# A change to a kernel

A Trainium2 kernel in raw Bass. Each change is traced through the code before it is run; then its result is given, and at the end why.

## The inputs

From the reference program:

~~~python
D_MODEL = 1024
BATCH = 1
SEQ = 512
DEPTH = 2
GRID_W = 64
CTX_LEN = 256
ATTN_HEADS = 4
ATTN_HEAD_DIM = 64
ATTN_V_DIM = 2 * ATTN_HEAD_DIM
ATTN_WIDTH = ATTN_HEADS * ATTN_V_DIM
QK_WIDTH = ATTN_HEADS * 2 * ATTN_HEAD_DIM
POOL_WINDOWS = (2, 4, 8, 16)
POOL_WIDTH = D_MODEL // 4
POOL_GROUP = POOL_WIDTH // len(POOL_WINDOWS)
CONV_WIDTH = D_MODEL // 4
CONV_KERNEL = 31
CONV_PAD = CONV_KERNEL // 2
MIX_WIDTH = ATTN_WIDTH + POOL_WIDTH + CONV_WIDTH
IN_WIDTH = 2 * QK_WIDTH + ATTN_WIDTH + POOL_WIDTH + 2 * CONV_WIDTH
SPLITS = (QK_WIDTH, 2 * QK_WIDTH, 2 * QK_WIDTH + ATTN_WIDTH,
          2 * QK_WIDTH + ATTN_WIDTH + POOL_WIDTH,
          2 * QK_WIDTH + ATTN_WIDTH + POOL_WIDTH + CONV_WIDTH)
FFN_HIDDEN = ((8 * D_MODEL + 3 * 256 - 1) // (3 * 256)) * 256
ROPE_THETA = 10000.0
EPS = 1e-6
BLOCK_Q = 128
DEPTH_2 = 1
V_HEAD_DIM = 128
QK_NOPE_DIM = 128
QK_ROPE_DIM = 64
Q_LORA_RANK = 256
KV_LORA_RANK = 256
MLA_HEADS = D_MODEL // (2 * V_HEAD_DIM)
def setup_inputs(seed=0):
    out = dict(first_inputs(seed))
    for name, value in second_inputs(seed + 1).items():
        if name != "x":
            out[name + "_2"] = value
    return out
def setup_inputs(seed=0):
    import zlib
    import numpy as np
    out = dict(_drawn_inputs(seed))
    spreads = {}
    factors = {'b_mod': 3.061,
     'norm1_g': 8.0,
     'q_norm_g': 8.0,
     'k_norm_g': 8.0,
     'lambda_q1': 6.71,
     'lambda_k1': 8.0,
     'lambda_q2': 27.064,
     'lambda_k2': 2.846,
     'subln_g': 46.277,
     'pool_scale': 8.0,
     'conv_dw_b': 64.0,
     'conv_ln_g': 64.0,
     'conv_ln_b': 64.0,
     'norm2_g': 6.446,
     'ctx_2': 6.376,
     'c_ctx_2': 2.701,
     'b_mod_2': 2.929,
     'g_norm_mix_2': 4.187,
     'g_norm_ffn_2': 16.298,
     'g_q_norm_2': 24.841,
     'w_uq_2': 3.503,
     'g_kv_norm_2': 24.499,
     'lb_fwd_2': 8.0,
     'lb_bwd_2': 8.0,
     'g_hgrn_norm_2': 44.445}
    for name, (base, spread) in spreads.items():
        noise = np.random.default_rng([zlib.crc32(name.encode()), seed]).standard_normal(out[name].shape)
        drawn = base * np.exp(spread * noise) if base else spread * noise
        out[name] = __import__('jax').numpy.asarray(drawn.astype(out[name].dtype))
    for name, factor in factors.items():
        out[name] = (out[name] * factor).astype(out[name].dtype)
    return out
~~~

## The kernel

This version passes the check below. Parts that the changes do not touch are left out, as marked.

~~~python
import math
from contextlib import ExitStack
import numpy as np
import concourse.bass as bass
from concourse import mybir
F32 = mybir.dt.float32
F32R = mybir.dt.float32r
I32 = mybir.dt.int32
ALU = mybir.AluOpType
ACT = mybir.ActivationFunctionType
AXX = mybir.AxisListType.X
P = 128
D = 1024
KD = D // P
LAT, CTX = 512, 256
TOK = LAT + CTX
# ... lines 17 to 22 left out
PAD = TAPS // 2
# ... lines 24 to 26 left out
POOL_LAT, POOL_CTX = WPAD, 3 * WPAD + LAT
CONV_W = PAD + LAT + PAD + CTX + PAD
CONV_LAT, CONV_CTX = PAD, 2 * PAD + LAT
HID = 2816
GROUPS = (6, 6, 6, 4)
MODN = 6 * D // 256
# ... lines 33 to 40 left out
C_ID, C_ONE, C_BLK, C_SWA, C_SWB, C_MF, C_MB, C_INVI, C_INVE, C_EPS, C_N = (
# ... lines 42 to 78 left out
def program(nc, a, out, layers=3):
    n_in = (10, 10, 14)
    base_in, base_out, base_ffn = [], [], []
# ... lines 82 to 89 left out
    parts = [[(0, LAT), (LAT, CTX)] if t == TOK else [(0, LAT)] for t in tok_all]
    units = []
    for l in range(3):
# ... lines 93 to 97 left out
        units.append(us)
    unit_base = [0, len(units[0]), len(units[0]) + len(units[1])]
    comps = (2, 2, 1)
# ... lines 101 to 120 stand in the diff
    w_out = [a["w_out"][0], a["w_out"][1], a["w_out_2"][0]]
    w_gate = [a["w_ffn_in"][0][:, 0:HID], a["w_ffn_in"][1][:, 0:HID], a["w_gate_2"][0]]
    w_up = [a["w_ffn_in"][0][:, HID:2 * HID], a["w_ffn_in"][1][:, HID:2 * HID], a["w_up_2"][0]]
# ... lines 124 to 138 left out
    def in_width(l, b):
        return sum(w for _, w in in_pieces(l, b))
    ctx = ExitStack()
    with ctx:
        def sb(name, shape, dt=F32, scope=ctx):
            return scope.enter_context(nc.sbuf_tensor(name, shape, dt))
        def sem(name):
            return ctx.enter_context(nc.semaphore(name))
        const = sb("const", [P, C_N])
        rot = sb("rot", [P, 2, TOK])
        col_a = sb("col_a", [P, A_ROWS])
        col_b = sb("col_b", [P, P])
        col_c = sb("col_c", [64, 8])
        cond = sb("cond", [P, 2, KD, 2])
        lam = sb("lam", [P, 2])
        lam_exp = sb("lam_exp", [P, 4])
        lam_prod = sb("lam_prod", [64, 4])
# ... lines 156 to 163 stand in the diff
        w_hi = sb("w_hi", [P, 2, 2048], F32R)
        w_lo = sb("w_lo", [P, 2, 2048], F32R)
        pool_wt = sb("pool_wt", [P, 2, P])
        mod_w = sb("mod_w", [P, 2, 2048])
# ... lines 168 to 177 left out
        h_hi = sb("h_hi", [P, KD, TOK], F32R)
# ... lines 179 to 194 left out
        h_lo = sb("h_lo", [P, KD, TOK], F32R)
# ... lines 196 to 210 left out
            v_nat = sb("v_nat", [P, TOK // P, 512], F32, s)
# ... lines 212 to 233 left out
        v_l = v_h
# ... lines 235 to 244 left out
        ps = ctx.enter_context(nc.psum_tensor("ps", [P, 4096], F32))
        ident = const[:, C_ID:C_ID + P]
        ones = const[:, C_ONE:C_ONE + P]
        eps = const[:, C_EPS:C_EPS + 1]
        const_in, vec_in, x_in_done, rot_in = sem("const_in"), sem("vec_in"), sem("x_in_done"), sem("rot_in")
        vec_t, cols_ready, cond_ready = sem("vec_t"), sem("cols_ready"), sem("cond_ready")
        lam_mul, lam_sum, lam_e = sem("lam_mul"), sem("lam_sum"), sem("lam_e")
# ... lines 252 to 258 stand in the diff
        n_sq, n_ss, n_std, n_xg, n_hi, n_h = (sem("n_sq"), sem("n_ss"), sem("n_std"), sem("n_xg"), sem("n_hi"),
                                              sem("n_h"))
        conv_sg = sem("conv_sg")
        p_sq, p_qg, p_ps, p_std, p_done = sem("p_sq"), sem("p_qg"), sem("p_ps"), sem("p_std"), sem("p_done")
        at_s, at_max, at_exp, at_a = sem("at_s"), sem("at_max"), sem("at_exp"), sem("at_a")
        at_t, at_copied, at_pv, at_saved = sem("at_t"), sem("at_copied"), sem("at_pv"), sem("at_saved")
        pad_ready, pool_ready = sem("pad_ready"), sem("pool_ready")
        m_sq, m_ss, m_std, m_o, m_hi, m_lo = (sem("m_sq"), sem("m_ss"), sem("m_std"), sem("m_o"), sem("m_hi"),
                                              sem("m_lo"))
# ... lines 268 to 281 left out
        act_step, dve_step, pool_step = sem("act_step"), sem("dve_step"), sem("pool_step")
        o_t, o_copied, stored = sem("o_t"), sem("o_copied"), sem("stored")
        block = ctx.enter_context(nc.Block())
        def ffn_blocks(l):
            b, g0 = base_ffn[l], 0
            for g in GROUPS:
# ... lines 288 to 293 stand in the diff
        q_scale = 1.0 / math.sqrt(192)
        @block.sync
        def _(sp):
            sp.dma_start(const[:, :], a["const"]).then_inc(const_in, 16)
# ... lines 298 to 309 left out
            for name, r in (("q_norm_g", B_QG), ("k_norm_g", B_KG)):
                for half in range(2):
                    sp.dma_start(vec_b[r:r + 2, 64 * half:64 * half + 64], a[name]).then_inc(vec_in, 16)
            for i, name in enumerate(("lambda_q1", "lambda_k1", "lambda_q2", "lambda_k2")):
                sp.dma_start(vec_c[2 * i:2 * i + 2, :], a[name]).then_inc(vec_in, 16)
            sp.dma_start(x_in[:, 0:4, :], a["x"][0].rearrange("(t p) d -> p t d", p=P)).then_inc(x_in_done, 16)
            sp.dma_start(x_in[:, 4:6, :], a["ctx"][0].rearrange("(t p) d -> p t d", p=P)).then_inc(x_in_done, 16)
            def load_mod(m):
# ... lines 318 to 324 stand in the diff
                sp.dma_start(mod_bias[0:1, i % 2, :], b_mod[l][cols].rearrange("(o n) -> o n", o=1)
                             ).then_inc(mod_landed[i % 2], 16)
            def load_in(l, b):
                n = base_in[l] + b
                s = n % 2
                if n >= 2:
                    sp.wait_ge(lo_ready, n - 1)
                w = in_width(l, b)
                to = raw[:, s, 0:KD * w].rearrange("p (k n) -> p k n", n=w)
                pieces = in_pieces(l, b)
                at = 0
                for first, width in pieces:
                    src = w_in[l][:, first:first + width].rearrange("(k p) n -> p k n", p=P)
                    if len(pieces) == 2:
                        sp.dma_start(to[:, :, at:at + width], src).then_inc(w_landed[s], 16)
                    else:
                        sp.dma_start(to[:, 0:4, :], src[:, 0:4, :]).then_inc(w_landed[s], 16)
                        sp.dma_start(to[:, 4:8, :], src[:, 4:8, :]).then_inc(w_landed[s], 16)
                    at += width
            def load_cols(n, s, weights, cols, k):
                sp.wait_ge(lo_ready, n - 1)
                to = raw[:, s, 0:k * 256].rearrange("p (k n) -> p k n", n=256)
# ... lines 347 to 352 stand in the diff
            for l in range(layers):
# ... lines 354 to 361 stand in the diff
                    else:
                        sp.wait_ge(pw_ps, 2 * l)
                    for g in range(4):
                        half = 64 * (g % 2)
# ... lines 366 to 372 stand in the diff
                    for k in range(2):
                        src = a["w_uq_2"][0][k * P:(k + 1) * P, :].rearrange("p (h n) -> p h n", h=HEADS)
                        sp.dma_start(w_uq[:, k, 0:512].rearrange("p (h n) -> p h n", h=HEADS), src[:, :, 0:P]).then_inc(uq_in, 16)
                        sp.dma_start(w_uq[:, k, 512:768].rearrange("p (h n) -> p h n", h=HEADS), src[:, :, P:192]
                                     ).then_inc(uq_in, 16)
                        sp.dma_start(w_ukv[:, k, :], a["w_ukv_2"][0][k * P:(k + 1) * P, :]).then_inc(uq_in, 16)
# ... lines 379 to 384 stand in the diff
                            sp.wait_ge(lo_ready, i * 2 + (b_up + s - 1))
                            to = raw[:, s, :].rearrange("p (k n) -> p k n", n=256)
                            cols = bass.ds(i * 256 + (g0 + s) * P, P)
                            for half, weights in ((0, w_gate[l]), (128, w_up[l])):
# ... lines 389 to 394 stand in the diff
                                      bass.ds(i * 512 + 256 * s, 256), g)
            for t in range(4):
                sp.wait_ge(o_copied, 2 * t + 2)
                sp.dma_start(out[0, t * P:(t + 1) * P, :], y_out[:, t, :]).then_inc(stored, 16)
            sp.wait_ge(stored, 64)
# ... lines 400 to 406 stand in the diff
                if u >= 1:
                    pe.wait_ge(at_copied, unit_base[l] + u)
                for k in range(us[u]["nk"] // P):
                    ins = pe.transpose(ps[:, 2048 + P * k:2048 + P * k + P], probs[:, u % 2, 0, P * k:P * k + P], ident)
                ins.then_inc(at_t, 1)
            def times_v(u):
                if not us[u]["last"]:
                    return
                j, nk = pv_number(l, u), us[u]["nk"] // P
                pe.wait_ge(at_copied, unit_base[l] + u + 1)
                if j > pv_base[l]:
                    pe.wait_ge(at_saved, j)
                gw = us[u]["gw"]
                for k in range(nk):
                    ins = pe.matmul(ps[:, 3072:3072 + gw], values(us[u]["k0"] // P + k, us[u]["h"]), probs_t[:, k, 0:gw],
                                    start=(k == 0), stop=(k == nk - 1))
                ins.then_inc(at_pv, 1)
            for u, v in enumerate(us):
                for c in range(nc_):
                    if u >= 1:
                        pe.wait_ge(at_exp, comp_base[l] + nc_ * (u - 1) + c + 1)
                    pieces = [(0, 256)] if v["nk"] == CTX else [(0, 512), (512, 256)]
                    terms = scores(v, c)
                    for k0, kw in pieces:
                        for j, (q, keys) in enumerate(terms):
# ... lines 432 to 446 stand in the diff
        def attention_act(act, l, output):
            us, nc_ = units[l], comps[l]
# ... lines 449 to 470 left out
                    save(u - 2)
# ... lines 472 to 478 stand in the diff
                e0, sm = probs[:, u % 2, 0, 0:nk], small[:, u % 2, :]
                dve.wait_ge(at_exp, comp_base[l] + nc_ * (u + 1))
                link(dve.reciprocal(sm[:, 4:4 + nc_], sm[:, 2:2 + nc_]))
                if nc_ == 2:
                    e1 = probs[:, u % 2, 1, 0:nk]
                    link(dve.tensor_scalar(e1, e1, sm[:, 5:6], lam[:, l:l + 1], ALU.mult, ALU.mult))
                    ins = dve.scalar_tensor_tensor(e0, e0, sm[:, 4:5], e1, ALU.mult, ALU.subtract)
                else:
                    ins = dve.tensor_scalar(e0, e0, sm[:, 4:5], None, ALU.mult)
                ins.then_inc(at_a, 1)
            done = 0
            for u, v in enumerate(us):
                for c in range(nc_):
# ... lines 492 to 500 stand in the diff
                        background(j)
# ... lines 502 to 509 stand in the diff
        def block_floats(n):
            for l in range(3):
                if n < base_out[l]:
# ... lines 513 to 523 left out
        def spans(width):
            return [(0, LAT), (LAT, CTX)] if width == TOK else [(0, LAT)]
        ORDER = [list(range(NCH_LAT, NCH)) + list(range(NCH_LAT)),
                 list(range(NCH - 1, NCH_LAT - 1, -1)) + list(range(NCH_LAT - 1, -1, -1))]
        STATE = [5, 6, 7, 0, 1, 2, 3, 4, 5, 6, 7]
        def state_at(c):
            return 1024 * (c % 2) + P * (c // 2)
        def last_layer_pe(pe, products, products_nat, block_ready):
# ... lines 532 to 610 left out
            for h in range(HEADS):
# ... lines 612 to 615 left out
                for k in range(2):
                    for t0, tw in spans(TOK):
                        at = 1024 * h + t0
# ... lines 619 to 621 left out
            for t in range(TOK // P):
                pe.wait_ge(l_taken, 7 + t)
                for k in range(2):
                    cols = w_ukv[:, k, :].rearrange("p (h n) -> p h n", n=256)[:, :, P:256]
# ... lines 626 to 628 left out
            pe.wait_ge(l_taken, 16)
            def scores(u, c):
# ... lines 631 to 637 stand in the diff
                    pe.wait_ge(m_std, 8 + h - 1)
                pe.matmul(ps[:, 1024 * (h % 2):1024 * (h % 2) + LAT], ones, mix_sq[:, h % 2, :], start=True, stop=True
                          ).then_inc(m_ss, 1)
        def last_layer_act(act, next_hi, split_hi):
            act.wait_ge(lb_diff, 1)
            act.activation(lb[:, :, 0, :], lb[:, :, 1, :], ACT.Sigmoid).then_inc(lb_ready, 1)
            for b in range(14):
                n = base_in[2] + b
                next_hi(n)
                at = 2048 * (n % 2)
# ... lines 648 to 723 left out
        def last_layer_dve(dve, link):
# ... lines 725 to 749 left out
            for h in range(HEADS):
                for d in range(2):
# ... lines 752 to 781 left out
                    for j, c in enumerate(ORDER[d][:-1]):
# ... lines 783 to 786 left out
                        else:
                            frm = g_state[:, P * STATE[j - 1]:P * STATE[j - 1] + P]
# ... lines 789 to 804 left out
            dve.tensor_tensor(kpe[:, :], kpe[:, :], l_tmp[:, 0:TOK], ALU.add).then_inc(l_norm, 1)
            for j in range(2):
                dve.wait_ge(l_up, 7 + j)
                dve.wait_ge(l_norm, 4)
                link(dve.tensor_tensor(l_tmp[:, 0:LAT], ps[:, 2048 + 1024 * j:2048 + 1024 * j + LAT], rot[:, 1, 0:LAT], ALU.mult))
                link(dve.tensor_tensor(q_rope[:, j, :], q_rope[:, j, :], rot[:, 0, 0:LAT], ALU.mult))
# ... lines 811 to 817 stand in the diff
                                  ).then_inc(m_lo, 1)
            for h in range(HEADS):
                dve.wait_ge(m_std, 8 + h + 1)
                link(dve.reciprocal(mix_root[:, h % 2, :], mix_root[:, h % 2, :]))
                dve.scalar_tensor_tensor(hq[:, h, :], hq[:, h, :], col_a[:, A_GHN:A_GHN + 1], mix_root[:, h % 2, :],
                                         ALU.mult, ALU.mult).then_inc(m_o, 1)
# ... lines 824 to 833 left out
        def _(pool):
# ... lines 835 to 838 left out
            steps = [0]
            def link(ins):
# ... lines 841 to 846 stand in the diff
                    split_lo(base_in[l] + b, b, block_floats(base_in[l] + b))
                if l < 2:
                    if l == 0:
                        pool.wait_ge(xt_done, XT_STEPS)
                    else:
                        pool.wait_ge(gemm_done, base_in[l])
# ... lines 853 to 895 left out
        def _(act):
# ... lines 897 to 930 left out
            for l in range(layers):
# ... lines 932 to 946 left out
                else:
                    for b in range(10):
                        n = base_in[l] + b
# ... lines 950 to 955 stand in the diff
                                                     ACT.Copy)
                            ins.then_inc(psum_free[n % 2], 1)
                        if b >= 8:
                            act.activation(conv_acc[:, b - 8, 0:T], ps[:, bank + 1024:bank + 1024 + T], ACT.Sigmoid
                                           ).then_inc(conv_sg, 1)
# ... lines 961 to 1048 left out
        def _(dve):
            steps = [0]
            def link(ins):
                steps[0] += 1
                ins.then_inc(dve_step, 1)
                dve.wait_ge(dve_step, steps[0])
            def mod_step(m, before):
# ... lines 1056 to 1062 stand in the diff
                                    ps[:, 3840:3844].rearrange("p (e c) -> p e c", c=2)).then_inc(mod_saved, 1)
                if m:
                    dve.tensor_copy(mod_row[:, mod_at[m] % 2, :], ps[0:2, 3584:3840]).then_inc(mod_copied, 1)
            def mod_list(ms):
                for m, before in zip(ms + [None], [None] + ms):
                    mod_step(m, before)
            def norm(ni, gain, mods_needed):
                T = norm_tokens(ni)
                l, which = ni // 2, ni % 2
                if ni < 6:
                    dve.wait_ge(mod_saved, mods_needed)
                    link(dve.scalar_tensor_tensor(gscale[:, :, :], modc[:, l % 2, 24 * which + 8:24 * which + 16, :], 1.0,
                                                  col_a[:, gain:gain + KD].unsqueeze(2).to_broadcast([P, KD, 2]),
                                                  ALU.add, ALU.mult))
                dve.wait_ge(n_std, ni + 1)
                link(dve.reciprocal(rstd[:, 0:T], rstd[:, 0:T]))
                def low(m):
                    dve.wait_ge(n_hi, KD * ni + m + 1)
# ... lines 1081 to 1096 left out
                    if m >= 1:
                        low(m - 1)
# ... lines 1099 to 1104 stand in the diff
                    for c, (t0, tw) in enumerate(sp_):
                        xt = x[:, bass.ds(pair * 4 + (2 * s + t), 1), t0:t0 + tw].squeeze(1)
                        gate = modc_flat[:, bass.ds(pair * 8 + (96 * (l % 2) + 2 * (chunk + 2 * s + t) + c), 1)]
                        at = 2048 * s + 1024 * t + t0
                        ins = dve.scalar_tensor_tensor(xt, ps[:, at:at + tw], gate, xt, ALU.mult, ALU.add)
                ins.then_inc(psum_free[s], 1)
# ... lines 1111 to 1128 left out
            dve.wait_ge(lam_e, 1)
            for l in range(2):
# ... lines 1131 to 1136 stand in the diff
                    for s in range(4):
                        tt, half = s // 2, s % 2
# ... lines 1139 to 1141 left out
                                        ).then_inc(x_ready, 1)
                norm(2 * l, (A_N1, A_N1 + 8, A_GM)[l], (8, 48, 72)[l])
# ... lines 1144 to 1153 stand in the diff
                        elif b < 8:
                            dve.wait_ge(pad_ready, 2 * l + 2)
                            for t0, tw in parts[l]:
                                at = POOL_CTX if t0 else POOL_LAT
                                ins = dve.tensor_copy(u_pool[:, b - 6, at:at + tw], ps[:, bank + t0:bank + t0 + tw])
                        else:
                            dve.wait_ge(pad_ready, 2 * l + 3)
                            dve.wait_ge(conv_sg, 2 * l + b - 7)
                            for t0, tw in parts[l]:
                                at = CONV_CTX if t0 else CONV_LAT
                                ins = dve.tensor_tensor(u_conv[:, b - 8, at:at + tw], ps[:, bank + t0:bank + t0 + tw],
                                                        conv_acc[:, b - 8, t0:t0 + tw], ALU.mult)
                        ins.then_inc(psum_free[n % 2], 1)
# ... lines 1167 to 1193 left out
                    width = CONV_W - 2 * PAD if l == 0 else LAT
                    def conv_tap(j):
                        k, t = j // 2, j % 2
                        w = col_b[:, 62 * l + 2 * k + t:62 * l + 2 * k + t + 1]
                        frm, acc = u_conv[:, t, k:k + width], conv_acc[:, t, 0:width]
# ... lines 1199 to 1201 left out
                        else:
                            dve.wait_ge(c_acc, 2 * TAPS * l + j - 1)
                            ins = dve.scalar_tensor_tensor(acc, frm, w, acc, ALU.mult, ALU.add)
# ... lines 1205 to 1211 stand in the diff
                            for t0, tw in parts[l]:
                                at = POOL_CTX if t0 else POOL_LAT
# ... lines 1214 to 1246 left out
                    for t in range(2):
# ... lines 1248 to 1262 stand in the diff
                            tile = bass.ds(i * 2 + s, 1)
# ... lines 1264 to 1271 left out
        def _(pe):
            def mod_step(m, before):
                if before:
                    pe.wait_ge(mod_copied, mod_at[before] + 1)
                    for e in range(2):
                        ins = pe.matmul(ps[:, 3840 + 2 * e:3842 + 2 * e], mod_row[:, mod_at[before] % 2, P * e:P * e + P],
                                        ident[0:2, 0:2], start=True, stop=True)
                    if not m:
                        ins.then_inc(mod_cols, 1)
                if m:
                    l, j = m
                    i = mod_at[m]
                    if i and not before:
                        pe.wait_ge(mod_saved, i)
                    pe.wait_ge(mod_landed[i % 2], 32 * (i // 2 + 1))
                    for k in range(KD):
                        pe.matmul(ps[0:2, 3584:3840], cond[:, l // 2, k, :], mod_w[:, i % 2, 256 * k:256 * k + 256],
                                  start=(k == 0), stop=False)
                    pe.matmul(ps[0:2, 3584:3840], ones[0:1, 0:2], mod_bias[0:1, i % 2, :], start=False, stop=True
                              ).then_inc(mod_sum, 1)
# ... lines 1292 to 1294 left out
            def norm(ni, next_block):
                pe.wait_ge(psum_free[0], next_block // 2) if next_block else None
                T = norm_tokens(ni)
                for m in range(KD):
                    pe.wait_ge(n_sq, KD * ni + m + 1)
# ... lines 1300 to 1308 stand in the diff
                    m = cols.stop - cols.start
                    for k in range(k_tiles):
                        if t == 0 and k_ready:
                            k_ready(k)
                        for j, (w, v) in enumerate(((wh, hi), (wh, lo), (wl, hi))):
                            for t0, tw in sp_:
# ... lines 1315 to 1322 stand in the diff
                    for k in range(KD):
# ... lines 1324 to 1329 stand in the diff
                if used is not None:
                    pe.wait_ge(psum_free[s], used)
# ... lines 1332 to 1349 left out
            for l in range(layers):
# ... lines 1351 to 1364 left out
                else:
                    for b in range(10):
                        n = base_in[l] + b
# ... lines 1368 to 1376 stand in the diff
                        w = T if i < 4 else TOK
# ... lines 1378 to 1388 left out
                    pe.wait_ge(p_done, 8 * l + 8)
# ... lines 1390 to 1396 stand in the diff
                        return ins
                    for h in range(HEADS):
# ... lines 1399 to 1401 left out
                        over(ones, lambda t0, tw: qk[:, 4 + h % 2, t0:t0 + tw], 1024 * (h % 2)).then_inc(m_ss, 1)
# ... lines 1403 to 1416 left out
                    pe.wait_ge(m_lo, 8 * l + 5)
                    for t in range(2):
                        pe.wait_ge(c_sq, 2 * l + t + 1)
                        ins = over(ones, lambda t0, tw: qk[:, 4 + t, t0:t0 + tw], 2048, t == 0, t == 1)
# ... lines 1421 to 1440 stand in the diff
                            block_ready(n, s, i + b_down // 2)
                            products(s, g, 256, parts[l], hid_hi, hid_lo,
                                     (lambda k: pe.wait_ge(f_lo, f_base(l, g0) + k + 1)) if s == 0 else None)
# ... lines 1444 to 1448 left out
            for t in range(8):
                if t >= 2:
                    pe.wait_ge(o_copied, t - 1)
                for k in range(4):
                    at = 1024 + 512 * (t % 2) + P * k
# ... lines 1454 to 1476 left out
~~~

## The check

Each version is built for the chip and then run in the instruction-level simulator with its race detector on. The run must end, and the outputs must be finite and agree with the reference within bounds. A version can fail by a data race, a semaphore race, a deadlock, NaN or inf, wrong values, a read of memory that it has not written, or a refusal by the build. The simulator fills memory that was never written with NaN and refuses most reads of bytes that still belong to an earlier tile.

## Change 1, to the kernel above

~~~diff
--- before.py
+++ after.py
@@ -101,20 +101,29 @@
     comp_base = [0, 2 * unit_base[1], 2 * unit_base[2]]
     pv_base = [0, 8, 12]
     mods_first = [(0, j) for j in range(8)]
-    mods_in = [[(0, j) for j in range(8, MODN)] + [(1, j) for j in range(MODN)], [(2, j) for j in range(MODN)], []]
-    if layers == 1:
-        mods_in[0] = mods_in[0][:16]
-    if layers == 2:
-        mods_in[1] = []
-    mod_at = {}
-    for m in mods_first + mods_in[0] + mods_in[1]:
-        mod_at[m] = len(mod_at)
-    mod_lists = [ms[-1] for ms in [mods_first] + mods_in if ms]
-    def unit_mods(l, u):
-        steps = list(zip(mods_in[l] + [None], [None] + mods_in[l])) if mods_in[l] else []
-        k = len(units[l])
-        mine = steps[u * len(steps) // k:(u + 1) * len(steps) // k]
-        return mine[:1], mine[1:]
+    mods_with = {}
+    todo = [(0, j) for j in range(8, MODN)]
+    for b, k in ((1, 2), (2, 2), (3, 2), (4, 2), (5, 2), (6, 1), (7, 1), (8, 2), (9, 2)):
+        mods_with[base_in[0] + b], todo = todo[:k], todo[k:]
+    if layers > 1:
+        for b in range(4):
+            mods_with[base_out[0] + b] = [(1, 2 * b), (1, 2 * b + 1)]
+    todo = [(2, j) for j in range(8)] if layers > 2 else []
+    for b, k in ((1, 1), (2, 2), (3, 2), (4, 2), (5, 1)):
+        mods_with[base_in[1] + b], todo = todo[:k], todo[k:]
+    straight = [(n, m) for n, ms in sorted(mods_with.items()) for m in ms]
+    mod_order = mods_first + [m for n, m in straight if n < base_ffn[0]]
+    mod_order += [(1, j) for j in range(8, MODN)] if layers > 1 else []
+    mod_order += [m for n, m in straight if n >= base_ffn[0]]
+    mod_order += [(2, j) for j in range(8, MODN)] if layers > 2 else []
+    mod_at = {m: i for i, m in enumerate(mod_order)}
+    def mod_both(m):
+        return m[0] == 0 or m[1] < 8
+    mod_block = {m: n for n, m in straight}
+    mod_ops = [0]
+    for m in mod_order:
+        mod_ops.append(mod_ops[-1] + (0 if m in mods_first else 2 * KD if mod_both(m) else KD))
+    FFN_MODS = {0: 8, GROUPS[0]: 8 + GROUPS[0], HID // P - GROUPS[3]: MODN - GROUPS[3]}
     w_mod = [a["w_mod"][0], a["w_mod"][1], a["w_mod_2"][0]]
     b_mod = [a["b_mod"][0], a["b_mod"][1], a["b_mod_2"][0]]
     w_in = [a["w_in"][0], a["w_in"][1], a["w_in_2"][0]]
@@ -156,8 +165,9 @@
         gsub = sb("gsub", [P, 2])
         modc = sb("modc", [P, 2, 48, 2])
         gscale = sb("gscale", [P, KD, 2])
-        mod_row = sb("mod_row", [2, 2, 256])
-        mod_bias = sb("mod_bias", [1, 2, 256])
+        mod_bias = sb("mod_bias", [P, 2, 256])
+        mod_ctx = sb("mod_ctx", [P, 2, 256])
+        mod_row = mod_ctx[0:2, :, :]
         small = sb("small", [P, 2, 8])
         x = sb("x", [P, KD, TOK])
         raw = sb("raw", [P, 2, 2048])
@@ -252,7 +262,7 @@
         xt_done, x_ready = sem("xt_done"), sem("x_ready")
         mod_landed = [sem("mod_landed0"), sem("mod_landed1")]
         mod_sum, mod_copied, mod_cols = sem("mod_sum"), sem("mod_copied"), sem("mod_cols")
-        mod_saved, gs_ready = sem("mod_saved"), sem("gs_ready")
+        mod_saved, mod_mul, bias_clear = sem("mod_saved"), sem("mod_mul"), sem("bias_clear")
         w_landed = [sem("w_landed0"), sem("w_landed1")]
         hi_ready, lo_ready, gemm_done = sem("hi_ready"), sem("lo_ready"), sem("gemm_done")
         psum_free = [sem("psum_free0"), sem("psum_free1")]
@@ -288,6 +298,20 @@
                 yield b, b + g, g0, g
                 b += g + 4
                 g0 += g
+        def ffn_mods(l, g0):
+            return l + 1 < layers and g0 in FFN_MODS
+        def mod_part(ring, part, both):
+            if part and both:
+                return mod_ctx[:, ring, :]
+            return mod_w[:, ring, 1024 * part:1024 * part + 256]
+        MOD_AT = 1792
+        def mod_save(copy, n):
+            ms = mods_with.get(n, [])
+            if ms:
+                l, j = ms[0]
+                at = 2048 * (n % 2) + MOD_AT
+                copy(modc[:, l % 2, 2 * j:2 * (j + len(ms)), :],
+                     ps[:, at:at + 4 * len(ms)].rearrange("p (e c) -> p e c", c=2)).then_inc(mod_saved, len(ms))
         def f_base(l, g0):
             return l * (HID // P) + g0
         ED = 2 * HEADS
@@ -318,7 +342,13 @@
                 l, j = m
                 i = mod_at[m]
                 if i >= 2:
-                    sp.wait_ge(mod_sum, i - 1)
+                    before = mod_order[i - 2]
+                    if before in mods_first:
+                        sp.wait_ge(mod_sum, i - 1)
+                    elif before in mod_block:
+                        sp.wait_ge(gemm_done, mod_block[before] + 1)
+                    else:
+                        sp.wait_ge(gemm_done, base_in[before[0]])
                 cols = slice(256 * j, 256 * j + 256)
                 sp.dma_start(mod_w[:, i % 2, :].rearrange("p (k n) -> p k n", n=256),
                              w_mod[l][:, cols].rearrange("(k p) n -> p k n", p=P)).then_inc(mod_landed[i % 2], 16)
@@ -347,6 +377,7 @@
                 src = weights[:, cols].rearrange("(k p) n -> p k n", p=P)
                 sp.dma_start(to[:, 0:k // 2, :], src[:, 0:k // 2, :]).then_inc(w_landed[s], 16)
                 sp.dma_start(to[:, k // 2:k, :], src[:, k // 2:k, :]).then_inc(w_landed[s], 16)
+            sp.wait_ge(bias_clear, 1)
             for m in mods_first:
                 load_mod(m)
             sp.dma_start(rot[:, :, :], a["rot_a"]).then_inc(rot_in, 16)
@@ -354,8 +385,11 @@
                 if l == 2:
                     sp.wait_ge(gemm_done, base_in[2])
                     sp.dma_start(ctx2_in[:, :, :], a["ctx_2"][0].rearrange("(t p) d -> p t d", p=P)).then_inc(ctx2_landed, 16)
-                for b in range(n_in[l]):
-                    load_in(l, b)
+                for b in range(n_in[l] + 1):
+                    if b < n_in[l]:
+                        load_in(l, b)
+                    for m in mods_with.get(base_in[l] + b - 1, []):
+                        load_mod(m)
                 if l < 2:
                     if l == 0:
                         sp.wait_ge(pad_ready, 1)
@@ -366,7 +400,7 @@
                         sp.dma_start(pool_wt[half:half + 64, g // 2, half:half + 64], a["pool_w"][l][g]).then_inc(pw_in, 16)
                 for b in range(2):
                     load_cols(base_out[l] + b, b, w_out[l], slice(256 * b, 256 * b + 256), KD)
-                for m in mods_in[l]:
+                for m in mods_with.get(base_out[l], []):
                     load_mod(m)
                 if l == 2:
                     sp.wait_ge(g_o, ED)
@@ -379,6 +413,9 @@
                     sp.dma_start(rot[:, :, :], a["rot_b"]).then_inc(rot_in, 16)
                 for b in range(2, 4):
                     load_cols(base_out[l] + b, b % 2, w_out[l], slice(256 * b, 256 * b + 256), KD)
+                for b in range(1, 4):
+                    for m in mods_with.get(base_out[l] + b, []):
+                        load_mod(m)
                 for b_up, b_down, g0, g in ffn_blocks(l):
                     with sp.Fori(0, g // 2) as i:
                         for s in range(2):
@@ -389,6 +426,15 @@
                                 sp.dma_start(to[:, :, half:half + 128],
                                              weights[:, cols].rearrange("(k p) n -> p k n", p=P)
                                              ).then_inc(w_landed[s], 16)
+                            if ffn_mods(l, g0):
+                                j = FFN_MODS[g0]
+                                sp.wait_ge(gemm_done, i * 2 + (b_up + s - 1))
+                                cols = bass.ds(i * 512 + 256 * (j + s), 256)
+                                sp.dma_start(mod_w[:, s, :].rearrange("p (k n) -> p k n", n=256),
+                                             w_mod[l + 1][:, cols].rearrange("(k p) n -> p k n", p=P)
+                                             ).then_inc(mod_landed[s], 16)
+                                sp.dma_start(mod_bias[0:1, s, :], b_mod[l + 1][cols].rearrange("(o n) -> o n", o=1)
+                                             ).then_inc(mod_landed[s], 16)
                     with sp.Fori(0, 2) as i:
                         for s in range(2):
                             load_cols(i * 2 + (b_down + s), s, w_down[l][g0 * P:(g0 + g) * P, :],
@@ -400,7 +446,7 @@
         mix_f = v_nat[:, 0:3, :].rearrange("p a b -> p (a b)").rearrange("p (s t) -> p s t", t=TOK)
         def pv_number(l, u):
             return pv_base[l] + sum(v["last"] for v in units[l][:u])
-        def attention_pe(pe, l, scores, values, mod_step):
+        def attention_pe(pe, l, scores, values):
             us, nc_ = units[l], comps[l]
             def turn(u):
                 pe.wait_ge(at_a, unit_base[l] + u + 1)
@@ -432,15 +478,10 @@
                             ins = pe.matmul(ps[:, 1024 * c + k0:1024 * c + k0 + kw], q, keys(v["k0"] + k0, kw),
                                             start=(j == 0), stop=(j == len(terms) - 1))
                     ins.then_inc(at_s, 1)
-                early, late = unit_mods(l, u)
-                for m, before in early:
-                    mod_step(m, before)
                 if u >= 2:
                     times_v(u - 2)
                 if u >= 1:
                     turn(u - 1)
-                for m, before in late:
-                    mod_step(m, before)
             times_v(len(us) - 2)
             turn(len(us) - 1)
             times_v(len(us) - 1)
@@ -472,7 +513,7 @@
             save(len(us) - 2)
             copy_turned(len(us) - 1)
             save(len(us) - 1)
-        def attention_dve(dve, l, link, mod_step, background):
+        def attention_dve(dve, l, link, background):
             us, nc_ = units[l], comps[l]
             def combine(u):
                 nk = us[u]["nk"]
@@ -492,9 +533,6 @@
                     dve.wait_ge(at_s, comp_base[l] + nc_ * u + c + 1)
                     dve.tensor_reduce(small[:, u % 2, c:c + 1], ps[:, 1024 * c:1024 * c + v["nk"]], AXX, ALU.max, negate=True
                                       ).then_inc(at_max, 1)
-                early, late = unit_mods(l, u)
-                for m, before in early:
-                    mod_step(m, before)
                 if background:
                     upto = (u + 1) * 2 * TAPS // len(us)
                     for j in range(done, upto):
@@ -502,8 +540,6 @@
                     done = upto
                 if u >= 1:
                     combine(u - 1)
-                for m, before in late:
-                    mod_step(m, before)
             combine(len(us) - 1)
         vec_dmas = 14 + 3 + 2 + 1 + 4 + 4
         XT_STEPS = 12
@@ -631,7 +667,7 @@
                 half = slice(64 * (u["h"] % 2), 64 * (u["h"] % 2) + 64)
                 return [(q_nope[:, u["h"], u["q"]:u["q"] + P], lambda k0, kw: k_nope[:, u["h"], k0:k0 + kw]),
                         (q_rope[half, u["h"] // 2, u["q"]:u["q"] + P], lambda k0, kw: kpe[half, k0:k0 + kw])]
-            attention_pe(pe, 2, scores, lambda kt, h: v_l[:, kt, h * P:h * P + P], None)
+            attention_pe(pe, 2, scores, lambda kt, h: v_l[:, kt, h * P:h * P + P])
             for h in range(HEADS):
                 pe.wait_ge(m_sq, 8 + h + 1)
                 if h >= 2:
@@ -811,7 +847,7 @@
                 ins = dve.tensor_tensor(q_rope[:, j, :], q_rope[:, j, :], l_tmp[:, 0:LAT], ALU.add)
                 ins.then_inc(l_turned, 1)
                 dve.wait_ge(l_turned, j + 1)
-            attention_dve(dve, 2, link, None, None)
+            attention_dve(dve, 2, link, None)
             for h in range(HEADS):
                 dve.wait_ge(m_hi, 16 + h + 1)
                 dve.tensor_tensor(h_lo[:, h, 0:LAT], o_mla[:, h, :], h_hi[:, h, 0:LAT].bitcast(F32), ALU.subtract
@@ -841,6 +877,7 @@
                 steps[0] += 1
                 ins.then_inc(pool_step, 1)
                 pool.wait_ge(pool_step, steps[0])
+            pool.memset(mod_bias[:, :, :], 0.0).then_inc(bias_clear, 1)
             pool.memset(pool_wt[:, :, :], 0.0).then_inc(pad_ready, 1)
             for l in range(layers):
                 for b in range(2):
@@ -950,6 +987,7 @@
                         next_hi(n)
                         bank = 2048 * (n % 2)
                         if b < 4:
+                            mod_save(lambda to, frm: act.activation(to, frm, ACT.Copy), n)
                             w = T if b < 2 else TOK
                             for t in range(2):
                                 ins = act.activation(qk[:, 2 * b + t, 0:w], ps[:, bank + 1024 * t:bank + 1024 * t + w],
@@ -1056,7 +1094,7 @@
                 if m:
                     dve.wait_ge(mod_sum, mod_at[m] + 1)
                 else:
-                    dve.wait_ge(mod_cols, mod_lists.index(before) + 1)
+                    dve.wait_ge(mod_cols, 1)
                 if before:
                     l, j = before
                     dve.tensor_copy(modc[:, l % 2, 2 * j:2 * j + 2, :],
@@ -1099,6 +1137,30 @@
                 if ni < 6:
                     low(KD - 1)
             modc_flat = modc[:, :, :, :].rearrange("p a b c -> p (a b c)")
+            modc_lat = modc[:, :, :, 0:1].rearrange("p a b c -> p (a b) c")
+            def mod_multiply(layer, both, ring, landed, base):
+                dve.wait_ge(mod_landed[ring], landed)
+                for step in range(2 * KD if both else KD):
+                    part = 1 - step % 2 if both else step % 2
+                    tile = step // 2 if both else KD // 2 * part + step // 2
+                    c = part if both else 0
+                    w, to = mod_w[:, ring, 256 * tile:256 * tile + 256], mod_part(ring, part, both)
+                    by = cond[:, layer // 2, tile, c:c + 1]
+                    if step >= 2:
+                        dve.wait_ge(mod_mul, base + (step - 1))
+                    elif step == 1 and both:
+                        dve.wait_ge(mod_mul, base + 1)
+                    if step >= 2:
+                        ins = dve.scalar_tensor_tensor(to, w, by, to, ALU.mult, ALU.add)
+                    elif both or step == 0:
+                        ins = dve.scalar_tensor_tensor(to, w, by, mod_bias[:, ring, :], ALU.mult, ALU.add)
+                    else:
+                        ins = dve.tensor_scalar(to, w, by, None, ALU.mult)
+                    ins.then_inc(mod_mul, 1)
+            def mods_multiply(n):
+                for m in mods_with.get(n, []):
+                    i = mod_at[m]
+                    mod_multiply(m[0], mod_both(m), i % 2, 32 * (i // 2 + 1), mod_ops[i])
             def add_to_x(pair, n0, s, l, chunk, sp_):
                 dve.wait_ge(gemm_done, pair * 2 + (n0 + 1))
                 for t in range(2):
@@ -1131,6 +1193,7 @@
                 link(dve.scalar_tensor_tensor(lam[:, l:l + 1], lam_exp[:, l:l + 1], LAMBDA_INIT[l],
                                               lam_exp[:, 2 + l:3 + l], ALU.add, ALU.subtract))
             mod_list(mods_first)
+            dve.wait_ge(cond_ready, 4)
             for l in range(layers):
                 T = tok_all[l]
                 if l == 2:
@@ -1144,10 +1207,14 @@
                 if l == 2:
                     last_layer_dve(dve, link)
                 else:
-                    for b in range(4, 10):
+                    for b in range(10):
                         n = base_in[l] + b
                         bank = 2048 * (n % 2)
+                        mods_multiply(n)
+                        if b < 4:
+                            continue
                         dve.wait_ge(gemm_done, n + 1)
+                        mod_save(dve.tensor_copy, n)
                         if b < 6:
                             ins = dve.tensor_copy(v_nat[:, :, 256 * (b - 4):256 * (b - 3)],
                                                   ps[:, bank:bank + 1536].rearrange("p (t n) -> p t n", n=256))
@@ -1205,7 +1272,8 @@
                         ins.then_inc(c_acc, 1)
                     for s in range(2):
                         dve.wait_ge(psum_free[s], base_out[l] // 2)
-                    attention_dve(dve, l, link, mod_step, conv_tap)
+                    attention_dve(dve, l, link, conv_tap)
+                    mods_multiply(base_out[l])
                     dve.wait_ge(pool_ready, l + 1)
                     for t in range(2):
                         for win, rows in ((win_s, slice(0, 64)), (win_t, slice(64, 128))):
@@ -1248,15 +1316,27 @@
                         dve.wait_ge(m_hi, 8 * l + 7 + t)
                         dve.tensor_tensor(h_lo[:, 6 + t, 0:T], mix_f[:, t, 0:T], h_hi[:, 6 + t, 0:T].bitcast(F32),
                                           ALU.subtract).then_inc(m_lo, 1)
-                with dve.Fori(0, 2) as i:
-                    for s in range(2):
-                        add_to_x(i, base_out[l] + s, s, l, 16, parts[l])
+                for b in range(4):
+                    if b >= 1:
+                        mods_multiply(base_out[l] + b)
+                    dve.wait_ge(gemm_done, base_out[l] + b + 1)
+                    mod_save(dve.tensor_copy, base_out[l] + b)
+                    add_to_x(b // 2, base_out[l] + b % 2, b % 2, l, 16, parts[l])
                 norm(2 * l + 1, (A_N2, A_N2 + 8, A_GF)[l], (24, 48, 72)[l])
                 for b_up, b_down, g0, g in ffn_blocks(l):
                     with dve.Fori(0, g // 2) as i:
                         for s in range(2):
                             f = i * 2 + (f_base(l, g0) + s)
+                            if ffn_mods(l, g0):
+                                j = FFN_MODS[g0]
+                                m = mod_at[l + 1, j]
+                                mod_multiply(l + 1, False, s, i * 32 + 32 * (m // 2 + 1),
+                                             i * (2 * KD) + (mod_ops[m] + s * KD))
                             dve.wait_ge(f_silu, f + 1)
+                            if ffn_mods(l, g0):
+                                dve.tensor_copy(modc_lat[:, bass.ds(i * 4 + (48 * ((l + 1) % 2) + 2 * (j + s)), 2), :],
+                                                ps[:, 2048 * s + MOD_AT:2048 * s + MOD_AT + 2].unsqueeze(2)
+                                                ).then_inc(mod_saved, 1)
                             dve.tensor_tensor(ffn_h[:, s, 0:T], ffn_sg[:, s, 0:T], ps[:, 2048 * s + 1024:2048 * s + 1024 + T],
                                               ALU.mult).then_inc(psum_free[s], 1)
                             dve.wait_ge(f_hi, f + 1)
@@ -1300,9 +1380,27 @@
                     for t0, tw in spans(T):
                         ins = pe.matmul(ps[:, t0:t0 + tw], ones, sq[:, m % 2, t0:t0 + tw], start=(m == 0), stop=(m == KD - 1))
                     ins.then_inc(n_ss, 1)
+            def mod_part_sum(s, k, ring, both):
+                at = 2048 * s + MOD_AT + 4 * k
+                for e in range(2):
+                    for part in range(2):
+                        to = at + 2 * e + part if both else at + e
+                        ins = pe.matmul(ps[:, to:to + 1], mod_part(ring, part, both)[:, P * e:P * e + P], ones[:, 0:1],
+                                        start=(both or part == 0), stop=(both or part == 1))
+                return ins
+            def mods_sum(n):
+                ms = mods_with.get(n, [])
+                if not ms:
+                    return None
+                def run():
+                    for k, m in enumerate(ms):
+                        pe.wait_ge(mod_mul, mod_ops[mod_at[m] + 1])
+                        ins = mod_part_sum(n % 2, k, mod_at[m] % 2, mod_both(m))
+                    return ins
+                return run
             def views(s, k, w):
                 return [t[:, s, 0:k * w].rearrange("p (k n) -> p k n", n=w) for t in (w_hi, w_lo)]
-            def products(s, k_tiles, width, sp_, hi, lo, k_ready=None):
+            def products(s, k_tiles, width, sp_, hi, lo, k_ready=None, then=None):
                 wh, wl = views(s, k_tiles, width)
                 for t in range((width + P - 1) // P):
                     cols = slice(t * P, min(width, t * P + P))
@@ -1315,8 +1413,10 @@
                                 at = 2048 * s + 1024 * t + t0
                                 ins = pe.matmul(ps[0:m, at:at + tw], w[:, k, cols], v[:, k, t0:t0 + tw],
                                                 start=(k == 0 and j == 0), stop=(k == k_tiles - 1 and j == 2))
+                if then:
+                    ins = then()
                 ins.then_inc(gemm_done, 1)
-            def products_nat(s, width, tiles):
+            def products_nat(s, width, tiles, then=None):
                 wh, wl = views(s, KD, width)
                 for t in range(tiles):
                     rows = slice(t * P, t * P + P)
@@ -1324,6 +1424,8 @@
                         for j, (w, v) in enumerate(((wh, h_hi), (wh, h_lo), (wl, h_hi))):
                             ins = pe.matmul(ps[:, 2048 * s + width * t:2048 * s + width * (t + 1)], v[:, k, rows],
                                             w[:, k, :], start=(k == 0 and j == 0), stop=(k == KD - 1 and j == 2))
+                if then:
+                    ins = then()
                 ins.then_inc(gemm_done, 1)
             def block_ready(n, s, used):
                 pe.wait_ge(lo_ready, n + 1)
@@ -1368,9 +1470,10 @@
                         block_ready(n, n % 2, n // 2 if n >= 2 else None)
                         kr = (lambda k: pe.wait_ge(n_h, KD * 2 * l + k + 1)) if b == 0 else None
                         if 4 <= b < 6:
-                            products_nat(n % 2, 256, TOK // P)
+                            products_nat(n % 2, 256, TOK // P, mods_sum(n))
                         else:
-                            products(n % 2, KD, in_width(l, b), spans(TOK if b in (2, 3) else T), h_hi, h_lo, kr)
+                            products(n % 2, KD, in_width(l, b), spans(TOK if b in (2, 3) else T), h_hi, h_lo, kr,
+                                     mods_sum(n))
                     for s in range(2):
                         pe.wait_ge(psum_free[s], base_out[l] // 2)
                     for i in range(8):
@@ -1390,7 +1493,7 @@
                     def scores(u, c):
                         return [(qk[64 * c:64 * c + 64, u["h"], u["q"]:u["q"] + P],
                                  lambda k0, kw: qk[64 * c:64 * c + 64, 4 + u["h"], k0:k0 + kw])]
-                    attention_pe(pe, l, scores, lambda kt, h: v_nat[:, kt, h * P:h * P + P], mod_step)
+                    attention_pe(pe, l, scores, lambda kt, h: v_nat[:, kt, h * P:h * P + P])
                     def over(lhs, src, at, first=True, last=True):
                         for t0, tw in parts[l]:
                             ins = pe.matmul(ps[:, at + t0:at + t0 + tw], lhs, src(t0, tw), start=first, stop=last)
@@ -1421,20 +1524,26 @@
                     ins.then_inc(c_ss, 1)
                     pe.wait_ge(m_lo, 8 * l + 6)
                     pe.wait_ge(c_yc, 2 * l + 2)
-                with pe.Fori(0, 2) as i:
-                    for s in range(2):
-                        n = i * 2 + (base_out[l] + s)
-                        block_ready(n, s, i + base_out[l] // 2)
-                        products(s, KD, 256, parts[l], h_hi, h_lo,
-                                 (lambda k: pe.wait_ge(m_lo, 8 * l + k + 1)) if s == 0 else None)
+                for b in range(4):
+                    n = base_out[l] + b
+                    block_ready(n, n % 2, n // 2)
+                    products(n % 2, KD, 256, parts[l], h_hi, h_lo,
+                             (lambda k: pe.wait_ge(m_lo, 8 * l + k + 1)) if b == 0 else None, mods_sum(n))
                 norm(2 * l + 1, base_ffn[l])
                 for b_up, b_down, g0, g in ffn_blocks(l):
+                    def mods_at(i, s):
+                        def run():
+                            m = mod_at[l + 1, FFN_MODS[g0]]
+                            pe.wait_ge(mod_mul, i * (2 * KD) + (mod_ops[m] + (s + 1) * KD))
+                            return mod_part_sum(s, 0, s, False)
+                        return run
                     with pe.Fori(0, g // 2) as i:
                         for s in range(2):
                             n = i * 2 + (b_up + s)
                             block_ready(n, s, i + b_up // 2)
                             products(s, KD, 256, parts[l], h_hi, h_lo,
-                                     (lambda k: pe.wait_ge(n_h, KD * (2 * l + 1) + k + 1)) if s == 0 else None)
+                                     (lambda k: pe.wait_ge(n_h, KD * (2 * l + 1) + k + 1)) if s == 0 else None,
+                                     mods_at(i, s) if ffn_mods(l, g0) else None)
                     with pe.Fori(0, 2) as i:
                         for s in range(2):
                             n = i * 2 + (b_down + s)
~~~

### Trace

1. The hunks, in order.
 - Schedule tables: `mods_with`, `mod_order`, `mod_at`, `mod_ops` and `FFN_MODS` replace `mods_in` and `unit_mods`.
 - SBUF: `mod_bias` grows to [P,2,256]. `mod_ctx` is new, with `mod_row` as its rows 0:2.
 - Semaphores: `mod_mul` and `bias_clear` come in, `gs_ready` goes.
 - Helpers: `mod_part` and `mod_save`, with PSUM column 2048*s+1792.
 - Sync queue: new gates for `mod_w` loads, and FFN loads inside `Fori`.
 - Attention: the mod steps leave PE and DVE.
 - Pool: a memset of `mod_bias`. ACT: `mod_save` for b < 4.
 - DVE: `mod_multiply` on input, output and FFN blocks, a latent-only save in the FFN, and a fixed `mod_cols` wait.
 - PE: `mod_part_sum` at the end of a product; the output loop is unrolled.

2. Do the tables cover every modulation? The FFN blocks take 22+16 = 38 numbers, so the bases are in 0, 52, 104; out 10, 62; ffn 14, 66. Layer 0 takes 2·5+1+1+2+2 = 16 pieces, j 8..23. Output blocks 10..13 take (1,0)..(1,7). Layer 1's inputs take 1+2+2+2+1 = 8 pieces of layer 2. `FFN_MODS` is {0:8, 6:14, 18:20} with groups of 6, 6 and 4, so j 8..23. Every column pair gets a piece.

3. Do the `mod_saved` totals match? First 8, then 24 after layer 0's inputs, 32 after its outputs, 48 after its FFN, 56 after layer 1's inputs and 72 after its FFN. The norms wait for 8, 24, 48, 48, 72, 72 in turn. ACT and DVE both increment, but every one of the first 24 precedes the output stage through `psum_free`, PE and `gemm_done`. The counts close.

4. Does the in-place product destroy an operand? With both columns, step 0 writes `mod_ctx` from tile 0. Step 1 writes tile 0 in place after `mod_mul` reaches base+1. Step 2 waits base+1, step 3 waits base+2, and the last, step 15, waits base+14, which is step 13 of the same part. Latent only: step 0 writes tile 0, step 1 multiplies tile 4 in place, step 2 adds tile 1 after base+1, and step 7 adds tile 7 after base+6. `mod_part` names tiles 0 and 4. Ordered and correct.

5. Is the bias counted once? Rows 1..127 are zeroed by Pool and `sp.wait_ge(bias_clear, 1)` precedes the first bias DMA. Row 0 alone carries it. Latent-only uses it only in part 0; with both columns each result takes it once. Closed.

6. Ring reuse. Mod 8 waits `mod_sum` 7, the reader of mod 6; mod 9 waits 8; mod 10 waits for the block of mod 8. `mod_row` is reused as `mod_ctx` only after DVE's `mod_cols` wait of 1, which follows PE's last read. In the FFN, block b_up+s waits for `gemm_done` of the preceding block, later than the ring's previous user two blocks back. `mod_landed` grows by 32 per ring use, as `i * 32 + 32 * (m // 2 + 1)` expects: piece m = 24 starts ring 0, an even position for s=0. Closed.

7. Accumulation bits: columns 1792.. lie in the bank 1536..2047, which the t=1 product also uses up to 1791. By the Trainium skill's page on PSUM, a start clears bits, not data, over the bank. The product group is already finished, and each latent pair closes before e=1 starts. Natural products end at 1536. Closed.

8. Bank sharing between readers at blocks 8 and 9 of layer 0. DVE runs `dve.wait_ge(gemm_done, n + 1)` then `mod_save(dve.tensor_copy, n)`, reading from column 1792. ACT's sigmoid reads `bank + 1024:bank + 1024 + T`, with T=768 up to 1791, so also 1536..1791. The same bank and all quadrants, and the `conv_sg` wait comes only after the save. The skill's PSUM page counts read against read as a collision on silicon. Nothing printed orders these two reads; both only read, so no data hazard exists beyond the bank. A possible fault, if the detector counts two reads.

9. Gate reads: `add_to_x` in layer 0 reads chunks 16..23, that is j 8..11, which ACT saved in blocks 1 and 2. ACT's later increment of `psum_free` orders them through PE. In the FFN the last-saved pieces are covered by the norm's wait. Closed.

10. Who writes the context column of `modc`? `mod_both` is false for (1, j≥8). Their save is `modc_lat[...]`, built from `modc[:, :, :, 0:1]`, so only column 0 is written. In slot 1 only (1, 0..7) get both columns, chunks 0..15. Chunks 16..47 of slot 1, column 1, have no writer in the printed code. The old code saved `2 * j:2 * j + 2, :` for all.

11. Does anything read them? Gates in layer 1 use c=0 only, if its parts are one span (`width ... else LAT` fits that). But `norm(3)`, l=1 and which=1, runs `scalar_tensor_tensor(gscale[:, :, :], modc[:, l % 2, 24 * which + 8:24 * which + 16, :], ...)`. That is `modc[:, 1, 32:40, :]`, both columns. Column 1 of chunks 32..39 is read on every schedule without ever having been written. Pieces j 16..19 fall in FFN group 6:14..19, all latent only. The guard `if ni < 6` admits ni=3. The result lands in `gscale` column 1, probably unused by 512 tokens, but the read happens.

12. Could slot 0 share this? Layer 0 filled both columns there before layer 2's latent-only saves, so `norm(5)` reads stale yet finite values. Slot 1 has no such earlier filling. An initial fill of `modc` would have to sit in left-out lines; none is printed and the diff adds none.

13. `cond_ready` 4 rests on left-out increments; nothing printed contradicts it. Growth of SBUF is small, 2 KiB for `mod_ctx` per partition.

14. Weighing: the half-written `modc` read in `norm(3)` is certain on every schedule. The two-reader bank overlap is earlier but counts only if read pairs are reported. The forecast is a read of never-written memory, seen as NaN fill in the second layer's second norm.

Verdict before the run: it reads memory that it has not written, or goes out of bounds (chance of passing: 22 in 100).

### Result

The version failed with a data race.

~~~text
PsumBankConflict: PSUM bank conflict (core 0): Activation READ(ps) and the earlier DVE READ(ps) both use PSUM bank 3, partitions 0-31, and nothing orders them: the earlier instruction is DVE instruction #306 and engine Activation is only synchronized with DVE instructions through #305.
Prior Instruction I-4498 : DVE TensorCopy out=[dt.float32@modc_set+80:[[192, 128], [1, 8]]] in=[dt.float32@ps_set+1792:[[4096, 128], [1, 8]]]  update:S[mod_saved]+=2
Current Instruction I-2000 : ACT Activation out=[dt.float32@conv_acc_set:[[1566, 128], [1, 768]]] in=[dt.float32@ps_set+1024:[[4096, 128], [1, 768]], 0, 1, 0] func=ActivationFunctionType.Sigmoid  update:S[conv_sg]++1
~~~

## Trying a fix

Step 8 found this: DVE instruction #306 is `mod_save` reading `ps` from 1792, and the unordered Activation read is block 8's sigmoid over 1024 to 1791; both touch bank 3. Block 9 repeats it in bank 7. The existing `conv_sg` wait must precede the save.

~~~diff
--- before.py
+++ after.py
@@ -1215,4 +1215,6 @@
                             continue
                         dve.wait_ge(gemm_done, n + 1)
+                        if b >= 8:
+                            dve.wait_ge(conv_sg, 2 * l + b - 7)
                         mod_save(dve.tensor_copy, n)
                         if b < 6:
@@ -1226,5 +1228,4 @@
                         else:
                             dve.wait_ge(pad_ready, 2 * l + 3)
-                            dve.wait_ge(conv_sg, 2 * l + b - 7)
                             for t0, tw in parts[l]:
                                 at = CONV_CTX if t0 else CONV_LAT
~~~

Each sigmoid increments `conv_sg`, so the save in blocks 8 and 9 now follows the other engine's read, while `mod_saved` keeps its totals. No printed wait of the sigmoid depends on that save, so a cycle is unlikely. The main risk is hidden until layer 1: `norm(3)` reads `modc` column 1 of chunks 32 to 39, which no printed line writes. If that read is reported, the version still fails. Chance of passing: 42 in 100.

The patched version failed with a data race.

~~~text
RaceCondition: Single-core race (core 0)
WRITE(mod_w) without proper synchronization with prior op WRITE(mod_w) that updates mod_landed0 to 496, but this WRITE only waited on mod_landed0 >= 480. Both are SDMA packets (numbered per (queue, engine) ring, over the whole run, in the order their producers registered them): prior is packets on HWDGE queue of SP (qSPDynamicHW) engines 0,1,2,3,4,5,6,7,8,9,10,11,12,13,14,15 (#124 on engine 0); current is packets on HWDGE queue of SP (qSPDynamicHW) engines 0,1,2,3,4,5,6,7,8,9,10,11,12,13,14,15 (#130 on engine 0): same ring (engine 0), but no packet from #124 up to (not including) #130 carries  [cut]
[cut]
~~~

### A second try, on top of the first

The bank conflict is gone, and a race that it hid now shows; the message is cut. Each ring 0 use adds 32, so 496 is piece 30's `mod_w` write, `(1, 6)`, used by block 13. The current write knows only 480, piece 28. It is piece 32, the first FFN load: `b_up` is 14, so its gate asks `gemm_done` 13, which leaves block 13 out. Step 6's two-block distance holds only between FFN blocks. A repair must wait for the preceding block, `b_up + s`, which covers both rings; its weights and modulations are already issued. The later groups and layer 1 have older predecessors. Step 11's unwritten `modc` column is still open, so a clearing of `modc` ahead of all saves goes in too.

~~~diff
--- before.py
+++ after.py
@@ -378,5 +378,5 @@
                 sp.dma_start(to[:, 0:k // 2, :], src[:, 0:k // 2, :]).then_inc(w_landed[s], 16)
                 sp.dma_start(to[:, k // 2:k, :], src[:, k // 2:k, :]).then_inc(w_landed[s], 16)
-            sp.wait_ge(bias_clear, 1)
+            sp.wait_ge(bias_clear, 2)
             for m in mods_first:
                 load_mod(m)
@@ -429,5 +429,5 @@
                             if ffn_mods(l, g0):
                                 j = FFN_MODS[g0]
-                                sp.wait_ge(gemm_done, i * 2 + (b_up + s - 1))
+                                sp.wait_ge(gemm_done, i * 2 + (b_up + s))
                                 cols = bass.ds(i * 512 + 256 * (j + s), 256)
                                 sp.dma_start(mod_w[:, s, :].rearrange("p (k n) -> p k n", n=256),
@@ -878,4 +878,5 @@
                 ins.then_inc(pool_step, 1)
                 pool.wait_ge(pool_step, steps[0])
+            pool.memset(modc[:, :, :, :].rearrange("p a b c -> p (a b c)"), 0.0).then_inc(bias_clear, 1)
             pool.memset(mod_bias[:, :, :], 0.0).then_inc(bias_clear, 1)
             pool.memset(pool_wt[:, :, :], 0.0).then_inc(pad_ready, 1)
~~~

At the first FFN load `gemm_done` 14 follows block 13's sum, which follows the multiply and the landing of piece 30. The preceding block never needs the gated load, so no cycle arises. `bias_clear` 2 puts both memsets before the first modulation DMA and so before every save, and `norm(3)` then reads finite values. The remaining risk is a further fault in layer 1 or in a left-out line that counts on the old gates. Chance of passing: 69 in 100.

The patched version passed the check.

The run confirms both order repairs together; it was not on a chip. `b_up + s` cures the race but over-orders: each load after the first now waits for a preceding block that did not use its ring. By the printed lines, one wait for `gemm_done` to reach `base_ffn[l]` before the loop, with the old gate kept inside it, would suffice. "holds only between FFN blocks" is false: pieces 31 and 33 are two blocks apart, 13 and 15, so ring 1 was covered. The `modc` clearing was not tested alone.

## Why change 1 failed

The deciding rule goes by bank and quadrant, although the bytes read are disjoint. The Trainium skill's page on PSUM says that a ScalarE read and a VectorE read of one bank and quadrant at once raise `PSUM_COLLISION` and mostly return wrong data. A chip would be harmed whenever the two overlap; no chip was run. Before the change, DVE in block 8 read only `bank + t0:bank + t0 + tw`, columns 0 to 767 in banks 0 and 1, while the sigmoid read banks 2 and 3, so in that block the two shared no bank.

The second fault has its own rule: a load into a ring must be ordered after the last use of that ring's old contents, which also places it after the old load's landing. Within one DMA ring a later write is not ordered after an earlier write, so the shared SP queue gives no help. Before the change, `load_mod` waited for `mod_sum` to reach `i - 1`, the count of the reader of the ring's previous piece.

The trace in hindsight. Step 8 found the exact pair and bank, and that nothing orders them. It then hedged with "A possible fault, if the detector counts two reads", and step 14 ranked it below the later `norm(3)` read. Its own cited page counts two reads as a collision, and layer 0 comes first.

Steps 10 and 11 hold on the printed lines: column 1 of chunks 32..39 has no printed writer. No run reported that read, and none tested it by itself; the patched version clears `modc` first.

Step 6 closed falsely, as the second run showed. It took the FFN gate to wait for the preceding block, but `i * 2 + (b_up + s - 1)` stops one block short of it. The first FFN load had its ring's last user in exactly that block. The first FFN piece is 32, not 24.

Step 13 counts 2 KiB of growth, but the old `mod_row` of equal size goes, so the net is zero.

To carry over. When a change packs a small result into the unused columns of a PSUM bank, list every engine that reads or writes the other columns of that bank in the same quadrants, and find what orders each pair of accesses by different engines, reads against reads included. When loads move into a loop, work out the first trip's wait against the last user of the same ring before the loop.
